# A change to a kernel

A Trainium2 kernel in Tile. Each change is traced through the code before it is run; then its result is given, and at the end why.

## The inputs

From the reference program:

~~~python
D_MODEL = 1024
BATCH = 1
SEQ = 1024
DEPTH = 2
DEC_BATCH = 8
DEC_SEQ = 8
PAST_LEN = 2048
PAGE_SIZE = 128
HEAD_DIM = 64
N_HEADS = 8
N_KV_HEADS = 2
GQA_GROUP = N_HEADS // N_KV_HEADS
D_ATTN = N_HEADS * HEAD_DIM
D_KV = N_KV_HEADS * HEAD_DIM
WINDOW = 128
BLOCK = 128
D_CONV = D_MODEL // 2
CONV_WIDTH = 31
POOL_WINDOWS = (2, 4, 8, 16)
N_POOL_GROUPS = len(POOL_WINDOWS)
POOL_GROUP_DIM = D_MODEL // N_POOL_GROUPS
POOL_BUF = max(POOL_WINDOWS) - 1
D_FF = -(-(8 * D_MODEL) // (3 * 256)) * 256
N_EVEN = (DEPTH + 1) // 2
N_ODD = DEPTH // 2
D_IN_EVEN = 2 * D_CONV + D_ATTN + 2 * D_KV
RMS_EPS = 1e-6
LN_EPS = 1e-5
NEG_INF = -1e30
kernel_name = 'hybrid_conv_swa_pool_decoder_step'
_drawn_inputs = setup_inputs
def setup_inputs(seed: int = 0) -> dict:
    key = jax.random.key(seed)
    ks = jax.random.split(key, 24)
    f32 = jnp.float32
    def nrm(k, shape, scale):
        return jax.random.normal(k, shape, f32) * scale
    win_buf = min(WINDOW, PAST_LEN)
    return {
        'x_prompt': nrm(ks[0], (BATCH, SEQ, D_MODEL), 1.0),
        'x_sample': nrm(ks[1], (DEC_BATCH, DEC_SEQ, D_MODEL), 1.0),
        'cache_conv': nrm(ks[2], (N_EVEN, DEC_BATCH, CONV_WIDTH - 1, D_CONV), 0.5),
        'cache_k': nrm(ks[3], (N_EVEN, DEC_BATCH, win_buf, N_KV_HEADS, HEAD_DIM), 1.0),
        'cache_v': nrm(ks[4], (N_EVEN, DEC_BATCH, win_buf, N_KV_HEADS, HEAD_DIM), 1.0),
        'state_pool': nrm(ks[5], (N_ODD, DEC_BATCH, POOL_BUF, D_MODEL), 1.0),
        'norm_mix': 1.0 + nrm(ks[6], (DEPTH, D_MODEL), 0.02),
        'norm_ffn': 1.0 + nrm(ks[7], (DEPTH, D_MODEL), 0.02),
        'w_in': nrm(ks[8], (N_EVEN, D_MODEL, D_IN_EVEN), D_MODEL ** -0.5),
        'q_norm': 1.0 + nrm(ks[9], (N_EVEN, HEAD_DIM), 0.02),
        'k_norm': 1.0 + nrm(ks[10], (N_EVEN, HEAD_DIM), 0.02),
        'sinks': nrm(ks[11], (N_EVEN, N_HEADS), 0.5),
        'w_dw': nrm(ks[12], (N_EVEN, CONV_WIDTH, D_CONV), CONV_WIDTH ** -0.5),
        'b_dw': nrm(ks[13], (N_EVEN, D_CONV), 0.02),
        'conv_norm_g': 1.0 + nrm(ks[14], (N_EVEN, D_CONV), 0.02),
        'conv_norm_b': nrm(ks[15], (N_EVEN, D_CONV), 0.02),
        'w_out': nrm(ks[16], (N_EVEN, D_CONV + D_ATTN, D_MODEL), (D_CONV + D_ATTN) ** -0.5),
        'w_pool': nrm(ks[17], (N_ODD, N_POOL_GROUPS, POOL_GROUP_DIM, POOL_GROUP_DIM), POOL_GROUP_DIM ** -0.5),
        'pool_scale': 1.0 + nrm(ks[18], (N_ODD, D_MODEL), 0.02),
        'w_gate': nrm(ks[19], (DEPTH, D_MODEL, D_FF), D_MODEL ** -0.5),
        'w_up': nrm(ks[20], (DEPTH, D_MODEL, D_FF), D_MODEL ** -0.5),
        'w_down': nrm(ks[21], (DEPTH, D_FF, D_MODEL), D_FF ** -0.5),
    }
def setup_inputs(seed=0):
    import zlib
    import numpy as np
    out = dict(_drawn_inputs(seed))
    spreads = {}
    factors = {'norm_ffn': 3.126,
     'q_norm': 25.55,
     'sinks': 165.458,
     'b_dw': 3.269,
     'conv_norm_g': 5.577,
     'conv_norm_b': 6.514,
     'pool_scale': 73.244}
    for name, (base, spread) in spreads.items():
        noise = np.random.default_rng([zlib.crc32(name.encode()), seed]).standard_normal(out[name].shape)
        drawn = base * np.exp(spread * noise) if base else spread * noise
        out[name] = __import__('jax').numpy.asarray(drawn.astype(out[name].dtype))
    for name, factor in factors.items():
        out[name] = (out[name] * factor).astype(out[name].dtype)
    return out
~~~

## The kernel

This version passes the check below.

~~~python
from collections import deque
from contextlib import ExitStack
import numpy as np
import concourse.bass as bass
import concourse.tile as tile
from concourse import mybir
from concourse.masks import make_identity
F32 = mybir.dt.float32
F32R = mybir.dt.float32r
BF16 = mybir.dt.bfloat16
AF = mybir.ActivationFunctionType
ALU = mybir.AluOpType
PSUM = bass.MemoryType.PSUM
P = 128
D = 1024
KT = D // P
SEQ = 1024
DEC = 8
NS = DEC * DEC
FF = 2816
FT = FF // P
CW = 31
HALO = CW - 1
CT = 4
HD = 64
NH = 8
WIN = 128
PB = 15
RMS_EPS = 1e-6
LN_EPS = 1e-5
NEG = -1e30
C0 = (0, 384, 768)
CWID = (384, 384, 320)
NC = 3
PC = (384, 384, 256)
HALF = (slice(0, 64), slice(64, 128))
IN_FIRST = ['a0', 'g0', 'k', 'a1', 'g1', 'v', 'q0', 'q1', 'q2', 'q3']
IN_FILL = ['a2', 'g2', 'a3', 'g3']
NB = 2
APART = (0, 3)
HEAD = (0, 2)
TAIL = (2, 0)
PRE = (False, True, True)
SS_PE = (False, True, True)
LATE = (False, False, False)
SQ_EARLY = (True, False, False)
EXTS_LATE = False
NT = 6
LAG = 4000.0
NORM_DVE = 0
CONV_LOW = 3000
POOL_LOW = 300
PRM = {}
def _prm_layout():
    at = 0
    for name, n in (('norm_mix', 2 * KT), ('norm_ffn', 2 * KT), ('pool_scale', KT), ('w_dw', CT * CW), ('b_dw', CT),
                    ('cn_g', CT), ('cn_b', CT), ('qg', 1), ('kg', 1), ('sinks', NH), ('sink_rows', 1), ('rcnt', 4 * 16)):
        PRM[name] = at
        at += n
    return at
NPRM = _prm_layout()
def _plan(layer):
    def mid(f):
        return [(n, layer, j) for j in range(f, f + NB) for n in ('gate', 'up')] + [('down', layer, j) for j in range(f, f + NB)]
    def apart(f, n):
        u, before = [], []
        for i in list(range(n)) * NC:
            g = f + i * NB
            gu = [(m, layer, j) for j in range(g, g + NB) for m in ('gate', 'up')]
            u += gu[:2] + before + gu[2:]
            before = [('down', layer, j) for j in range(g, g + NB)]
        return u + before
    h, t = HEAD[layer], TAIL[layer]
    u = apart(0, h) if h else []
    last = FT - t * NB
    for f in range(h * NB, last, NB):
        u += mid(f)
    if t:
        u += apart(last, t)
    return u
def _units():
    u = [('in', n) for n in IN_FIRST + IN_FILL]
    u += [('out', k) for k in range(KT)]
    return u + _plan(0) + [('pool', 0), ('pool', 1)] + _plan(1)
UNITS = _units()
def r32(ap):
    return ap.bitcast(F32)
class Paced:
    def __init__(self, engine, rate, fixed):
        self.engine, self.rate, self.fixed, self.t = engine, rate, fixed, 0.0
    def __getattr__(self, name):
        f = getattr(self.engine, name)
        def call(*a, **k):
            if name in ('matmul', 'transpose'):
                src = k.get('rhs', k.get('in_'))
                n = 1
                for d in (src.shape[1:] if name == 'matmul' else [P]):
                    n *= d
                self.t += n / 2.4 * (1 if src.dtype == F32R else 4) + 3
            else:
                n = 1
                for d in (k['out'] if 'out' in k else a[0]).shape[1:]:
                    n *= d
                self.t += n * self.rate + self.fixed
            return f(*a, **k)
        return call
class Weights:
    def __init__(self, nc, w_ap, raw_pool):
        self.nc, self.w, self.raw = nc, w_ap, raw_pool
        self.slots, self.kept = deque(), []
        self.loaded, self.next, self.ahead = deque(), 0, 1
    def add_pool(self, pool, n, name):
        self.slots.extend((pool, f"{name}{i}") for i in range(n))
    def load(self, convert=True):
        nc = self.nc
        if self.next >= len(UNITS):
            return
        slot = self.slots.popleft()
        pool, nm = slot
        raw = self.raw.tile([P, 1024], F32, tag="raw", name="raw")
        hi = pool.tile([P, 1024], F32R, tag=nm + "h", name="whi")
        lo = pool.tile([P, 1024], F32R, tag=nm + "l", name="wlo")
        nc.sync.dma_start(out=raw, in_=self.w[self.next])
        unit = UNITS[self.next]
        scale = 0.5 if unit[0] == 'in' and unit[1][0] == 'a' else 1.0
        if unit[0] != 'pool':
            self.slots.append(slot)
        else:
            self.kept.append(slot)
        self.loaded.append((hi, lo))
        self.next += 1
        def conv():
            self.S.activation(hi, raw, AF.Copy, scale=scale)
            if scale == 1.0:
                self.V.tensor_tensor(lo, raw, r32(hi), ALU.subtract)
            else:
                self.V.scalar_tensor_tensor(lo, raw, scale, r32(hi), ALU.mult, ALU.subtract)
        if not convert:
            return conv
        conv()
    def release(self):
        self.slots.extend(self.kept)
        self.kept = []
    def take(self, n):
        while len(self.loaded) < n + self.ahead and self.next < len(UNITS):
            self.load()
        return [self.loaded.popleft() for _ in range(n)]
class Act:
    def __init__(self, pool, c):
        w = CWID[c]
        self.hi, self.lo = [None, None], [None, None]
        for h in range(2):
            self.hi[h] = pool.tile([P, 4, w], F32R, tag=f"xh{c}{h}", name=f"xh{c}{h}")
            self.lo[h] = pool.tile([P, 4, w], F32R, tag=f"xl{c}{h}", name=f"xl{c}{h}")
    def __call__(self, kt):
        return self.hi[kt // 4][:, kt % 4, :], self.lo[kt // 4][:, kt % 4, :]
def body(tc, I, O):
    with ExitStack() as ctx:
        ctx.enter_context(tc.manual_schedule(engines={mybir.EngineType.PE}))
        _body(ctx, tc, I, O)
def _body(ctx, tc, I, O):
    nc = tc.nc
    V, S, T, G = Paced(nc.vector, 1.04, 65), Paced(nc.scalar, 0.85, 190), Paced(nc.tensor, 0, 0), nc.gpsimd
    cp = ctx.enter_context(tc.tile_pool(name="const", bufs=1))
    xp = ctx.enter_context(tc.tile_pool(name="xp", bufs=1))
    tp = ctx.enter_context(tc.tile_pool(name="tp", bufs=1))
    wraw = ctx.enter_context(tc.tile_pool(name="wraw", bufs=2))
    wa = ctx.enter_context(tc.tile_pool(name="wa", bufs=1))
    ps = ctx.enter_context(tc.tile_pool(name="ps", bufs=7, space=PSUM))
    st = ctx.enter_context(tc.tile_pool(name="st", bufs=1, space=PSUM))
    W = Weights(nc, I['w'], wraw)
    W.V, W.S = V, S
    W.add_pool(wa, 3, "wa")
    prm = cp.tile([P, NPRM], F32, name="prm")
    def pcol(name, i=0, n=1):
        return prm[:, PRM[name] + i:PRM[name] + i + n]
    def tmp():
        return tp.tile([P, 384], F32, tag="t", bufs=NT, name="t")
    def small(n):
        return tp.tile([P, 8], F32, tag="sm", bufs=8, name="sm")[:, :n]
    def bank():
        return ps.tile([P, 512], F32, tag="ps", name="ps")
    def sbank():
        return st.tile([P, 512], F32, tag="st", name="st")
    later, bg = [], deque()
    def flush():
        todo, later[:] = list(later), []
        for f in todo:
            f()
        pump()
    def pump(slack=0.0):
        while bg and V.t < T.t + slack:
            bg.popleft()()
        V.t = max(V.t, T.t - LAG)
    def low(n):
        return tc.high_priority(offset=-n)
    def mm3(out, pairs):
        n = len(pairs)
        for i, ((wh, wl), (xh, xl)) in enumerate(pairs):
            T.matmul(out=out, lhsT=wh, rhs=xh, start=i == 0, stop=False)
            T.matmul(out=out, lhsT=wh, rhs=xl, start=False, stop=False)
            T.matmul(out=out, lhsT=wl, rhs=xh, start=False, stop=i == n - 1)
        flush()
    def wcol(u, k):
        cs = slice(k * P, (k + 1) * P)
        return u[0][:, cs], u[1][:, cs]
    def split(dst, src):
        S.activation(dst[0], src, AF.Copy)
        V.tensor_tensor(dst[1], src, r32(dst[0]), ALU.subtract)
    def split_scaled(dst, src, g):
        S.activation(dst[0], src, AF.Identity, scale=g)
        V.scalar_tensor_tensor(dst[1], src, g, r32(dst[0]), ALU.mult, ALU.subtract)
    def rsqrt_of(r, p, w, e, then=None):
        r0 = tp.tile([P, 384], F32, tag="r0", bufs=1, name="r0")[:, :w]
        ev = (RMS_EPS, LN_EPS)[e]
        S.activation(r0, p, AF.Abs_reciprocal_sqrt, scale=-2.0, bias=eps[:, e:e + 1])
        S.activation(r, r0, AF.Square)
        def newton():
            V.scalar_tensor_tensor(r, p, -0.5 * ev, r, ALU.add, ALU.mult)
            V.scalar_tensor_tensor(r, r, 1.5, r0, ALU.add, ALU.mult)
            if then is not None:
                then()
        later.append(newton)
    class Norm:
        def __init__(self, c):
            self.c, self.w, self.n = c, CWID[c], 0
        def feed(self, src):
            if self.n == 0:
                self.sum = tp.tile([P, 384], F32, tag="ss", bufs=1, name="ss")[:, :self.w]
                S.activation(self.sum, src, AF.Square)
            else:
                q = tmp()[:, :self.w]
                S.activation(q, src, AF.Square)
                V.tensor_tensor(self.sum, self.sum, q, ALU.add)
            self.n += 1
        def on_pe(self, src):
            b = bank()[:, :self.w]
            for kt in range(KT):
                q = tmp()[:, :self.w]
                S.activation(q, src[:, kt, :], AF.Square)
                T.matmul(out=b, lhsT=ones_d, rhs=q, start=kt == 0, stop=kt == KT - 1)
            self.rs = tp.tile([P, 384], F32, tag=f"rs{self.c}", bufs=1, name="rs")[:, :self.w]
            rsqrt_of(self.rs, b, self.w, 0)
        def finish(self, then=None):
            self.rs = tp.tile([P, 384], F32, tag=f"rs{self.c}", bufs=1, name="rs")[:, :self.w]
            b = sbank()[:, :self.w]
            T.matmul(out=b, lhsT=ones_d, rhs=self.sum, start=True, stop=True)
            rsqrt_of(self.rs, b, self.w, 0, then)
    conv = tc.tile_pool(name="conv", bufs=1, side="right")
    cvp = conv.__enter__()
    acc = [cvp.tile([P, SEQ + NS], F32, tag=f"acc{i}", name=f"acc{i}") for i in range(CT)]
    convx = tc.tile_pool(name="convx", bufs=2, side="right")
    cxp = convx.__enter__()
    X = [Act(xp, c) for c in range(NC)]
    norms = [None] * NC
    Y = [None] * NC
    kv_pool = tc.tile_pool(name="kv", bufs=1)
    kvp = kv_pool.__enter__()
    kz = kvp.tile([P, 2, SEQ + NS], F32, name="kz")
    v_tok = kvp.tile([P, 9, P], F32, name="v_tok")
    x0_pool = tc.tile_pool(name="x0", bufs=1)
    x0p = x0_pool.__enter__()
    ones_d = cp.tile([P, P], F32, name="ones_d")
    V.memset(ones_d, -0.5 / D)
    eps = cp.tile([P, 2], F32, name="eps")
    V.memset(eps[:, 0:1], RMS_EPS)
    V.memset(eps[:, 1:2], LN_EPS)
    ones_h = cp.tile([P, P], F32, name="ones_h")
    V.memset(ones_h, 0.0)
    V.memset(ones_h[0:HD, 0:HD], -0.5 / HD)
    V.memset(ones_h[HD:P, HD:P], -0.5 / HD)
    ident = cp.tile([P, P], F32, name="ident")
    make_identity(nc, ident)
    ones_v = cp.tile([P, P], F32, name="ones_v")
    V.memset(ones_v, -0.5 / 512)
    x0, w0 = [], []
    for c in range(NC):
        x0.append(x0p.tile([P, KT, CWID[c]], F32, tag=f"x0{c}", name=f"x0{c}"))
        for k in range(0, KT, 2):
            nc.sync.dma_start(out=x0[c][:, k:k + 2, :], in_=I[f'x{c}'][:, k:k + 2, :])
            if c == 0 and k == 0:
                G.dma_start(out=prm, in_=I['prm'])
            if c == 0 and k in (0, 4, 6):
                w0.append(W.load(False))
    G.memset(kz[HD:P, 0, :], 0.0)
    G.memset(kz[0:HD, 1, :], 0.0)
    for kt in range(KT):
        if kt in (1, 4):
            w0.pop(0)()
        split_scaled(X[0](kt), x0[0][:, kt, :], pcol('norm_mix', kt))
    def squares(c):
        norms[c] = Norm(c)
        if not SS_PE[c]:
            for kt in range(KT):
                norms[c].feed(x0[c][:, kt, :])
    def measure(c):
        def scale():
            for kt in range(KT):
                V.tensor_tensor(x0[c][:, kt, :], x0[c][:, kt, :], norms[c].rs, ALU.mult)
                split_scaled(X[c](kt), x0[c][:, kt, :], pcol('norm_mix', kt))
        if SS_PE[c]:
            norms[c].on_pe(x0[c])
        else:
            norms[c].finish()
        if PRE[c]:
            later.append(scale)
    def scaled(b, c):
        if PRE[c]:
            return b
        t = tmp()[:, :CWID[c]]
        V.tensor_tensor(t, b, norms[c].rs, ALU.mult)
        return t
    V.tensor_scalar(pcol('qg'), pcol('qg'), HD ** -0.5, None, ALU.mult)
    def conv_taps(ct, e, es, t0, t1, then=None):
        s = acc[ct][:, SEQ:].rearrange("p (b t) -> p b t", b=DEC)
        left[ct] += CW
        def tap(k):
            left[ct] -= 1
            wk = pcol('w_dw', ct * CW + k)
            todo = [(acc[ct][:, t0:t1], e[:, t0 + k:t1 + k])]
            if t1 == SEQ:
                todo.append((s, es[:, :, k:k + DEC]))
            for dst, src in todo:
                if k == 0:
                    V.tensor_scalar(dst, src, wk, pcol('b_dw', ct), ALU.mult, ALU.add)
                else:
                    V.scalar_tensor_tensor(dst, src, wk, dst, ALU.mult, ALU.add)
        for k in range(CW):
            bg.append(lambda k=k: tap(k))
        if then is not None:
            bg.append(then)
    ln_done = [False] * NC
    left = [0] * CT
    def take_y(c):
        if Y[c] is None:
            Y[c] = Act(xp, c)
    def ln_start(c):
        w = CWID[c]
        cs = slice(C0[c], C0[c] + w)
        mb = bank()[:, :w]
        for ct in range(CT):
            T.matmul(out=mb, lhsT=ones_v, rhs=acc[ct][:, cs], start=ct == 0, stop=ct == CT - 1)
        def center():
            sqs = []
            for ct in range(CT):
                V.scalar_tensor_tensor(acc[ct][:, cs], mb, 2.0, acc[ct][:, cs], ALU.mult, ALU.add)
                sq = tmp()[:, :w]
                S.activation(sq, acc[ct][:, cs], AF.Square)
                sqs.append(sq)
            later.append(lambda: var(sqs))
        def var(sqs):
            vb = bank()[:, :w]
            for ct in range(CT):
                T.matmul(out=vb, lhsT=ones_v, rhs=sqs[ct], start=ct == 0, stop=ct == CT - 1)
            r = tp.tile([P, 384], F32, tag="r", bufs=1, name="r")[:, :w]
            rsqrt_of(r, vb, w, 1, lambda: out(r))
        def out(r):
            ts = []
            take_y(c)
            for ct in range(CT):
                t = tmp()[:, :w]
                V.tensor_tensor(t, acc[ct][:, cs], r, ALU.mult)
                S.activation(t, t, AF.Silu, scale=pcol('cn_g', ct), bias=pcol('cn_b', ct))
                ts.append(t)
            for ct in range(CT):
                split(Y[c](4 + ct), ts[ct])
            ln_done[c] = True
        later.append(center)
    def project(u, c):
        b = bank()[:, :CWID[c]]
        mm3(b, [(wcol(u, k), X[c](k)) for k in range(KT)])
        return b
    class Glu:
        def __init__(self, ct):
            self.ct = ct
            while ct > 1 and left[ct - 2]:
                if bg:
                    bg.popleft()()
                else:
                    flush()
            self.e = cxp.tile([P, HALO + SEQ], F32, tag="ext", bufs=2, name="ext")
            self.es = cxp.tile([P, DEC, HALO + DEC], F32, tag="exts", bufs=2, name="exts")
            V.memset(self.e[:, 0:HALO], 0.0)
            G.dma_start(out=self.es[:, :, 0:HALO], in_=I['cconv'][:, ct])
            self.u = W.take(2)
        def a(self, c):
            self.b = project(self.u[0], c)
        def g(self, c):
            b, bg_ = self.b, project(self.u[1], c)
            if self.ct == 0 and c == 0:
                measure(0)
            later.append(lambda: self.out(c, b, bg_))
        def out(self, c, b, bg_):
            e, es, w = self.e, self.es, CWID[c]
            th = tmp()[:, :w]
            S.activation(th, scaled(bg_, c), AF.Tanh, scale=0.5)
            ar = scaled(b, c)
            pump(1300.0)
            V.scalar_tensor_tensor(e[:, HALO + C0[c]:HALO + C0[c] + PC[c]], th[:, :PC[c]], 1.0, ar[:, :PC[c]], ALU.add, ALU.mult)
            if c == 2:
                V.scalar_tensor_tensor(es[:, :, HALO:], th[:, 256:320].rearrange("p (b t) -> p b t", b=DEC), 1.0,
                                       ar[:, 256:320].rearrange("p (b t) -> p b t", b=DEC), ALU.add, ALU.mult)
            if self.ct in APART:
                conv_taps(self.ct, e, es, C0[c], C0[c] + PC[c],
                          (lambda: later.append(lambda: ln_start(c))) if self.ct == 3 else None)
            elif c == 2:
                conv_taps(self.ct, e, es, 0, SEQ)
            if c == 2:
                G.dma_start(out=O['conv_p'][:, self.ct], in_=e[:, SEQ:])
                G.dma_start(out=O['conv_s'][:, self.ct], in_=es[:, :, DEC:])
    def head_norm(b, c, dsts, g):
        w = CWID[c]
        us, sq = scaled(b, c), tmp()[:, :w]
        S.activation(sq, us, AF.Square)
        def fin():
            m = sbank()[:, :w]
            T.matmul(out=m, lhsT=ones_h, rhs=sq, start=True, stop=True)
            r = tp.tile([P, 384], F32, tag="r", bufs=1, name="r")[:, :w]
            def out():
                for rows, dst in dsts:
                    V.scalar_tensor_tensor(dst, us[rows], g[rows], r[rows], ALU.mult, ALU.mult)
            rsqrt_of(r, m, w, 0, out)
        later.append(fin)
    def values(b, c):
        w = CWID[c]
        if PRE[c]:
            vt = tmp()[:, :w]
            S.activation(vt, b, AF.Copy)
        else:
            vt = scaled(b, c)
        if c == 2:
            G.dma_start(out=O['v_p'], in_=vt[:, 128:256])
            G.dma_start(out=O['v_s'], in_=vt[:, 256:320])
        def fin():
            tb = bank()
            nf = PC[c] // P
            for j in range(nf):
                T.transpose(out=tb[:, j * P:(j + 1) * P], in_=vt[:, j * P:(j + 1) * P], identity=ident)
            S.activation(v_tok[:, 3 * c:3 * c + nf, :], tb[:, :nf * P].rearrange("p (j d) -> p j d", d=P), AF.Copy)
            if c == 2:
                tb = bank()
                T.transpose(out=tb[0:NS, 0:P], in_=vt[:, 256:320], identity=ident)
                S.activation(v_tok[0:NS, 8, :], tb[0:NS, 0:P], AF.Copy)
        later.append(fin)
    def heads(name, u, c):
        b = project(u, c)
        w, o = CWID[c], C0[c]
        if name == 'k':
            head_norm(b, c, [(HALF[kv], kz[HALF[kv], kv, o:o + w]) for kv in range(2)], pcol('kg'))
        elif name == 'v':
            values(b, c)
        else:
            head_norm(b, c, [(slice(0, P), q_sb[:, int(name[1]), o:o + w])], pcol('qg'))
    gl = Glu(0)
    u, = W.take(1)
    for c in range(NC):
        gl.a(c)
        if c == 0:
            squares(0)
        if c + 1 < NC and SQ_EARLY[c + 1]:
            squares(c + 1)
        gl.g(c)
        if c + 1 < NC and not SQ_EARLY[c + 1]:
            squares(c + 1)
        if c + 1 < NC and not LATE[c + 1]:
            measure(c + 1)
        if c == 0:
            w0.pop(0)()
        heads('k', u, c)
        if c + 1 < NC and LATE[c + 1]:
            measure(c + 1)
            flush()
    flush()
    x0_pool.__exit__(None, None, None)
    att = tc.tile_pool(name="att", bufs=1)
    ap = att.__enter__()
    q_sb = ap.tile([P, 4, SEQ + NS], F32, name="q_sb")
    bias = ap.tile([P, NH, 2 * P], BF16, name="bias")
    bias_s = ap.tile([P, 4, 192], BF16, name="bias_s")
    for i in range(2):
        bt = ap.tile([P, 4, 256], F32, tag="P", bufs=2, name="P")
        nc.sync.dma_start(out=bt, in_=I['bias'][:, 4 * i:4 * i + 4])
        S.activation(bias[:, 4 * i:4 * i + 4], bt, AF.Copy)
    bt = ap.tile([P, 4, 256], F32, tag="P", bufs=2, name="P")
    nc.sync.dma_start(out=bt[:, :, :192], in_=I['bias_s'])
    S.activation(bias_s, bt[:, :, :192], AF.Copy)
    qbd = ap.tile([P, DEC, 2, 32], F32, name="qbd")
    G.memset(qbd, 0.0)
    for name in IN_FIRST[3:]:
        if name[0] == 'a':
            gl = Glu(int(name[1]))
            for c in range(NC):
                gl.a(c)
                gl.g(c)
        elif name[0] != 'g':
            u, = W.take(1)
            for c in range(NC):
                heads(name, u, c)
    fill = deque()
    for ct in (2, 3):
        gl = []
        def open_glu(ct=ct, gl=gl):
            gl.append(Glu(ct))
        for c in range(NC):
            def fa(c=c, gl=gl, open_glu=open_glu):
                if not gl:
                    open_glu()
                gl[0].a(c)
            fill.append(fa)
            fill.append(lambda c=c, gl=gl: gl[0].g(c))
    def filler():
        if fill:
            fill.popleft()()
        else:
            flush()
    G.dma_start(out=O['k_old'], in_=I['ck_nat'])
    G.dma_start(out=O['v_old'], in_=I['cv_nat'])
    ck = ap.tile([P, DEC, P], F32, tag="P", bufs=2, name="P")
    nc.sync.dma_start(out=ck, in_=I['ck'])
    cv = ap.tile([P, DEC, P], F32, tag="PT", bufs=2, name="PT")
    nc.sync.dma_start(out=cv, in_=I['cv'])
    filler()
    filler()
    k_new = ap.tile([P, P], F32, name="k_new")
    for kv, rows in enumerate(HALF):
        G.dma_start(out=O['k_p'][rows], in_=kz[rows, kv, SEQ - P:SEQ])
        G.dma_start(out=O['k_s'][rows], in_=kz[rows, kv, SEQ:])
        S.activation(k_new[rows, 0:NS], kz[rows, kv, SEQ:], AF.Copy)
        S.activation(k_new[rows, NS:], kz[rows, kv, 0:P - NS], AF.Copy)
    def softmax(pt, m, sink, n, w):
        es_, den = small(4), small(4)
        V.tensor_scalar(m, m, -1.0, None, ALU.mult)
        V.tensor_tensor(es_, m, sink, ALU.add)
        for g in range(n):
            S.activation(pt[:, g, :w], pt[:, g, :w], AF.Exp, bias=m[:, g:g + 1], accum_out=den[:, g:g + 1])
        S.activation(es_, es_, AF.Exp)
        def over():
            V.tensor_tensor(den, den, es_, ALU.add)
            V.reciprocal(den, den)
            for g in range(n):
                if g < NORM_DVE:
                    V.tensor_scalar(pt[:, g, :w], pt[:, g, :w], den[:, g:g + 1], None, ALU.mult)
                else:
                    S.activation(pt[:, g, :w], pt[:, g, :w], AF.Identity, scale=den[:, g:g + 1])
        later.append(over)
    for kv in range(2):
        rows = slice(kv * HD, kv * HD + HD)
        V.tensor_copy(qbd[rows, :, kv, :].rearrange("p b (g t) -> p b g t", g=4),
                      q_sb[rows, :, SEQ:].rearrange("p g (b t) -> p b g t", b=DEC))
    p_s = ap.tile([P, 4, 192], F32, tag="P", bufs=2, name="P")
    m_s = small(4)
    for t in range(4):
        b = bank()
        for bb in range(2):
            T.matmul(out=b[bb * 64:bb * 64 + 64, 0:P], lhsT=qbd[:, 2 * t + bb].rearrange("p v r -> p (v r)"),
                     rhs=ck[:, 2 * t + bb, :], start=True, stop=True)
        T.matmul(out=b[:, P:2 * P], lhsT=qbd[:, 2 * t:2 * t + 2].rearrange("p b v r -> p (b v r)"), rhs=k_new,
                 start=True, stop=True)
        V.tensor_tensor_reduce(out=p_s[:, t, 0:192], in0=b[:, 0:192], in1=bias_s[:, t, :], scale=1.0, scalar=pcol('sink_rows'),
                               op0=ALU.add, op1=ALU.max, accum_out=m_s[:, t:t + 1])
    softmax(p_s, m_s, pcol('sink_rows').broadcast_to([P, 4]), 4, 192)
    filler()
    pts = ap.tile([P, 2, 512], F32, tag="PT", bufs=2, name="PT")
    tb, tb2 = bank(), bank()
    for t in range(4):
        T.transpose(out=tb[:, t * P:(t + 1) * P], in_=p_s[:, t, 0:P], identity=ident)
        T.transpose(out=tb2[0:NS, t * P:(t + 1) * P], in_=p_s[:, t, P:192], identity=ident)
    S.activation(pts[:, 0, :], tb, AF.Copy)
    V.tensor_copy(pts[0:NS, 1, :], tb2[0:NS, :])
    def sample_out():
        av = bank()
        for b in range(DEC):
            T.matmul(out=av[:, b * 64:b * 64 + 64], lhsT=cv[:, b, :], rhs=pts[:, 0, b * 64:b * 64 + 64], start=b == 0,
                     stop=False, skip_group_check=True)
        T.matmul(out=av, lhsT=v_tok[0:NS, 8, :], rhs=pts[0:NS, 1, :], start=False, stop=True, skip_group_check=True)
        for kv in range(2):
            rows = slice(kv * HD, kv * HD + HD)
            src = av[rows, :].rearrange("p (b v g t) -> p v g b t", b=DEC, v=2, g=4)[:, kv]
            dst = q_sb[rows, :, SEQ:].rearrange("p g (b t) -> p g b t", b=DEC)
            for g in range(4):
                S.activation(dst[:, g], src[:, g], AF.Copy)
    steps = [(n, gp) for n in range(8) for gp in range(2)]
    probs, pts_of, avs = {}, {}, {}
    def scores(i):
        n, gp = steps[i]
        nk = P if n == 0 else 2 * P
        pt = probs[i] = ap.tile([P, 4, 256], F32, tag="P", bufs=2, name="P")
        m = small(4)
        for gi in range(2):
            g = 2 * gp + gi
            b = bank().rearrange("p (v k) -> p v k", v=2)
            T.matmul(out=b[:, :, :nk], lhsT=q_sb[:, g, n * P:(n + 1) * P], rhs=kz[:, :, (n + 1) * P - nk:(n + 1) * P],
                     start=True, stop=True)
            for kv in range(2):
                V.tensor_tensor_reduce(out=pt[:, 2 * gi + kv, :nk], in0=b[:, kv, :nk], in1=bias[:, 2 * g + kv, 256 - nk:],
                                       scale=1.0, scalar=pcol('sinks', 2 * g + kv), op0=ALU.add, op1=ALU.max,
                                       accum_out=m[:, 2 * gi + kv:2 * gi + kv + 1])
        softmax(pt, m, pcol('sinks', gp * 4, 4), 4, nk)
    def turn(i):
        n, gp = steps[i]
        pt = probs.pop(i)
        ptt = pts_of[i] = ap.tile([P, 2, 2, 2, P], F32, tag="PT", bufs=2, name="PT")
        for j in range(1 if n == 0 else 2):
            tb = bank()
            for x in range(4):
                T.transpose(out=tb[:, x * P:(x + 1) * P], in_=pt[:, x, j * P:(j + 1) * P], identity=ident)
            S.activation(ptt[:, j], tb.rearrange("p (g v q) -> p v g q", g=2, v=2), AF.Copy)
    def values_out(i):
        n, gp = steps[i]
        nh = 1 if n == 0 else 2
        if gp == 0:
            avs[n] = bank()
        ptt, av = pts_of.pop(i), avs[n]
        for j in range(nh):
            for kv, rows in enumerate(HALF):
                T.matmul(out=av[rows, gp * 256:gp * 256 + 256], lhsT=v_tok[:, n + 1 - nh + j, rows],
                         rhs=ptt[:, j, kv].rearrange("p g q -> p (g q)"), start=j == 0, stop=j == nh - 1,
                         skip_group_check=True)
        if gp == 1:
            S.activation(q_sb[:, :, n * P:(n + 1) * P], av.rearrange("p (g q) -> p g q", g=4), AF.Copy)
    scores(0)
    filler()
    sample_out()
    scores(1)
    def attn_split(c):
        take_y(c)
        src = q_sb[:, :, C0[c]:C0[c] + CWID[c]]
        split((Y[c].hi[0], Y[c].lo[0]), src)
    for i in range(16):
        if i != 15:
            filler()
        if i == 14:
            attn_split(0)
        turn(i)
        if i + 2 < 16:
            scores(i + 2)
        values_out(i)
    while fill:
        filler()
    attn_split(1)
    attn_split(2)
    convx.__exit__(None, None, None)
    att.__exit__(None, None, None)
    kv_pool.__exit__(None, None, None)
    rp = ctx.enter_context(tc.tile_pool(name="res", bufs=1))
    wb = ctx.enter_context(tc.tile_pool(name="wb", bufs=1))
    W.add_pool(wb, 3, "wb")
    W.ahead = 2
    res = []
    for c in range(NC):
        r = rp.tile([P, KT, CWID[c]], F32, name=f"res{c}")
        nc.sync.dma_start(out=r, in_=I[f'x{c}'])
        res.append(r)
    def kblock(units, src, c, after=None):
        for o in range(KT):
            b = bank()[:, :CWID[c]]
            mm3(b, [(wcol(u, o), src(j)) for j, u in enumerate(units)])
            V.tensor_tensor(res[c][:, o, :], b, res[c][:, o, :], ALU.add)
            if after is not None:
                after(c, o)
    def feed(c, o, gname, goff):
        if o == 0:
            norms[c] = Norm(c)
            X[c] = Act(xp, c)
        split_scaled(X[c](o), res[c][:, o, :], pcol(gname, goff + o))
        norms[c].feed(res[c][:, o, :])
    ua = W.take(3)
    for c in range(NC):
        kblock(ua, Y[c], c)
    while bg or any(left):
        if bg:
            bg.popleft()()
        else:
            flush()
    W.ahead = 0
    uc = W.take(5)
    W.ahead = 2
    for c in range(NC):
        while not ln_done[c]:
            flush()
        kblock(uc, lambda j, c=c: Y[c](3 + j), c, after=lambda c, o: later.append(lambda: feed(c, o, 'norm_ffn', 0)))
        if c < NC - 1:
            later.append(lambda c=c: later.append(norms[c].finish))
    flush()
    flush()
    conv.__exit__(None, None, None)
    hp = ctx.enter_context(tc.tile_pool(name="h", bufs=1, side="right"))
    def gate_up(ug, uu, h, j, c):
        w = CWID[c]
        bg = bank()[:, :w]
        mm3(bg, [(wcol(ug, k), X[c](k)) for k in range(KT)])
        if not hasattr(norms[c], 'rs'):
            norms[c].finish()
            flush()
        rs = norms[c].rs
        t, t2 = tmp()[:, :w], tmp()[:, :w]
        V.tensor_tensor(t, bg, rs, ALU.mult)
        S.activation(t, t, AF.Silu)
        bu = bank()[:, :w]
        mm3(bu, [(wcol(uu, k), X[c](k)) for k in range(KT)])
        V.tensor_tensor(t2, bu, rs, ALU.mult)
        V.tensor_tensor(t, t, t2, ALU.mult)
        split((h[0][:, j, :w], h[1][:, j, :w]), t)
    def hidden(i):
        return [hp.tile([P, NB, 384], F32R, tag=f"h{n}{i}", name=f"h{n}{i}") for n in 'hl']
    def hsrc(h, c):
        return lambda j: (h[0][:, j, :CWID[c]], h[1][:, j, :CWID[c]])
    def ffn(layer, before, after, done):
        def apart(n, final):
            wait = []
            for c in range(NC):
                if not final:
                    before(c)
                for b in range(n):
                    h = hidden(len(seen) % 2)
                    seen.append(h)
                    for j in range(NB):
                        gate_up(*W.take(2), h, j, c)
                        if wait:
                            wait.pop()()
                    def finish(h=h, c=c, b=b):
                        last = final and b == n - 1
                        kblock(W.take(NB), hsrc(h, c), c, after=after if last else None)
                        if last:
                            done(c)
                    wait.append(finish)
            wait.pop()()
        seen = []
        head, tail = HEAD[layer], TAIL[layer]
        if head:
            apart(head, False)
        else:
            for c in range(NC):
                before(c)
        end = FT // NB - tail
        for b in range(head, end):
            hs = [hidden(c) for c in range(NC)]
            last = not tail and b == end - 1
            for j in range(NB):
                ug, uu = W.take(2)
                for c in range(NC):
                    gate_up(ug, uu, hs[c], j, c)
            ud = W.take(NB)
            for c in range(NC):
                kblock(ud, hsrc(hs[c], c), c, after=after if last else None)
                if last:
                    done(c)
        if tail:
            apart(tail, True)
    hist = [hp.tile([P, 16 + PB + 384], F32, name=f"hist{i}") for i in range(2)]
    for t in hist:
        V.memset(t[:, 0:16], 0.0)
    ext = [t[:, 16:] for t in hist]
    halo = hp.tile([P, KT, PB], F32, name="halo")
    V.memset(halo, 0.0)
    def sums(e, g, n):
        cur, wd = e, 1
        for lev in range(g + 1):
            lo = PB - (2 ** (g + 1) - 2 * wd)
            nx = ptmp()
            if len(e.shape) == 3:
                nx = nx[:, :DEC * (PB + n)].rearrange("p (b t) -> p b t", b=DEC)
                V.tensor_tensor(nx[:, :, lo:], cur[:, :, lo:], cur[:, :, lo - wd:PB + n - wd], ALU.add)
            else:
                V.tensor_tensor(nx[:, lo:PB + n], cur[:, lo:PB + n], cur[:, lo - wd:PB + n - wd], ALU.add)
            cur, wd = nx, 2 * wd
        return cur, 1.0 / wd
    def pool_in(c):
        norms[c].finish()
        flush()
        X[c] = Act(xp, c)
        with low(POOL_LOW):
            r = norms[c].rs
            n = PC[c]
            for kt in range(KT):
                g = kt // 2
                gain = pcol('norm_mix', KT + kt)
                e, d = ext[kt % 2], ptmp()
                V.tensor_copy(e[:, 0:PB], halo[:, kt, :])
                V.scalar_tensor_tensor(e[:, PB:PB + n], res[c][:, kt, :n], gain, r[:, :n], ALU.mult, ALU.mult)
                V.tensor_copy(halo[:, kt, :], e[:, n:n + PB])
                s, inv = ptmp(), 0.5 / 2 ** g
                w = 2 * 2 ** g
                if g == 0:
                    V.tensor_tensor(s[:, PB:PB + n], e[:, PB:PB + n], e[:, PB - 1:PB - 1 + n], ALU.add)
                else:
                    V.tensor_tensor_scan(s[:, 0:PB + n], e[:, 0:PB + n], hist[kt % 2][:, 16 - w:16 - w + PB + n], 0.0,
                                         ALU.add, ALU.subtract)
                V.scalar_tensor_tensor(d[:, 0:n], s[:, PB:PB + n], inv, e[:, PB:PB + n], ALU.mult, ALU.subtract)
                if c == 0:
                    t = small16()
                    V.tensor_tensor(t, s[:, PB:PB + 16], pcol('rcnt', 16 * g, 16), ALU.mult)
                    V.tensor_tensor(d[:, 0:16], t, e[:, PB:PB + 16], ALU.subtract)
                if c == 2:
                    es = ptmp()[:, :DEC * (PB + DEC)].rearrange("p (b t) -> p b t", b=DEC)
                    G.dma_start(out=es[:, :, 0:PB], in_=I['spool'][:, kt])
                    V.scalar_tensor_tensor(es[:, :, PB:], res[c][:, kt, 256:].rearrange("p (b t) -> p b t", b=DEC), gain,
                                           r[:, 256:].rearrange("p (b t) -> p b t", b=DEC), ALU.mult, ALU.mult)
                    s, inv = sums(es, g, DEC)
                    V.scalar_tensor_tensor(d[:, 256:320].rearrange("p (b t) -> p b t", b=DEC), s[:, :, PB:], inv,
                                           es[:, :, PB:], ALU.mult, ALU.subtract)
                    G.dma_start(out=O['pool_s'][:, kt], in_=es[:, :, DEC:])
                split(X[c](kt), d[:, :CWID[c]])
            if c == 2:
                G.dma_start(out=O['pool_p'], in_=halo)
    def small16():
        return hp.tile([P, 16], F32, tag="s16", bufs=2, name="s16")
    def ptmp():
        return hp.tile([P, 400], F32, tag="pt", bufs=4, name="pt")
    up = []
    def pool_mix(c):
        d = X[c]
        for o in range(KT):
            g = o // 2
            b = bank()[:, :CWID[c]]
            mm3(b, [(wcol(up[g // 2], ((g % 2) * 2 + k) * 2 + o % 2), d(2 * g + k)) for k in range(2)])
            V.scalar_tensor_tensor(res[c][:, o, :], b, pcol('pool_scale', o), res[c][:, o, :], ALU.mult, ALU.add)
            feed(c, o, 'norm_ffn', KT)
        if c == NC - 1:
            W.release()
    def feed_sq(c, o):
        if o == 0:
            norms[c] = Norm(c)
        norms[c].feed(res[c][:, o, :])
    def emit_y(c, o):
        if o % 2 == 1:
            nc.sync.dma_start(out=O[f'y{c}'][:, o - 1:o + 1, :], in_=res[c][:, o - 1:o + 1, :])
    ffn(0, lambda c: None, feed_sq, lambda c: later.append(lambda: pool_in(c)))
    flush()
    up.extend(W.take(2))
    ffn(1, pool_mix, emit_y, lambda c: None)
_OUT = {'conv_p': (P, CT, HALO), 'conv_s': (P, CT, DEC, HALO), 'k_p': (P, P), 'v_p': (P, P), 'k_s': (P, NS), 'v_s': (P, NS),
        'k_old': (DEC, 120, P), 'v_old': (DEC, 120, P), 'pool_p': (P, KT, PB), 'pool_s': (P, KT, DEC, PB),
        'y0': (P, KT, 384), 'y1': (P, KT, 384), 'y2': (P, KT, 320)}
def layout(inp):
    f = np.float32
    A = {}
    x = np.concatenate([inp['x_prompt'][0], inp['x_sample'].reshape(NS, D)], 0)
    xt = x.T.reshape(KT, P, SEQ + NS).transpose(1, 0, 2)
    for c in range(NC):
        A[f'x{c}'] = xt[:, :, C0[c]:C0[c] + CWID[c]]
    def kcols(w):
        return w.reshape(KT, P, P).transpose(1, 0, 2).reshape(P, KT * P)
    w_in = inp['w_in'][0]
    w_out = inp['w_out'][0]
    heads = w_out[512:].reshape(2, 4, HD, D)
    units = []
    for u in UNITS:
        if u[0] == 'in':
            n = u[1]
            if n[0] == 'a':
                w = w_in[:, int(n[1]) * P:int(n[1]) * P + P]
            elif n[0] == 'g':
                w = w_in[:, 512 + int(n[1]) * P:512 + int(n[1]) * P + P]
            elif n[0] == 'q':
                j = int(n[1])
                w = np.concatenate([w_in[:, 1024 + j * HD:1024 + (j + 1) * HD], w_in[:, 1024 + (4 + j) * HD:1024 + (5 + j) * HD]], 1)
            elif n == 'k':
                w = w_in[:, 1536:1664]
            else:
                w = w_in[:, 1664:1792]
            units.append(kcols(w))
        elif u[0] == 'out':
            k = u[1]
            units.append(heads[:, k].reshape(P, D) if k < 4 else w_out[(k - 4) * P:(k - 3) * P])
        elif u[0] in ('gate', 'up'):
            w = inp['w_gate' if u[0] == 'gate' else 'w_up'][u[1]]
            units.append(kcols(w[:, u[2] * P:(u[2] + 1) * P]))
        elif u[0] == 'down':
            units.append(inp['w_down'][u[1]][u[2] * P:(u[2] + 1) * P])
        else:
            w = inp['w_pool'][0][2 * u[1]:2 * u[1] + 2]
            units.append(w.reshape(2, 2, P, 256).transpose(2, 0, 1, 3).reshape(P, 1024))
    A['w'] = np.stack(units)
    def cols(v):
        return v.reshape(-1, P).T
    prm = np.zeros((P, NPRM), f)
    def put(name, a):
        prm[:, PRM[name]:PRM[name] + a.shape[1]] = a
    put('norm_mix', cols(inp['norm_mix']))
    put('norm_ffn', cols(inp['norm_ffn']))
    put('pool_scale', cols(inp['pool_scale']))
    put('w_dw', inp['w_dw'][0].reshape(CW, CT, P).transpose(2, 1, 0).reshape(P, CT * CW))
    put('b_dw', cols(inp['b_dw']))
    put('cn_g', cols(inp['conv_norm_g']))
    put('cn_b', cols(inp['conv_norm_b']))
    put('qg', np.tile(inp['q_norm'][0], 2)[:, None])
    put('kg', np.tile(inp['k_norm'][0], 2)[:, None])
    put('sinks', np.tile(inp['sinks'][0].reshape(2, 4).T.reshape(1, NH), (P, 1)))
    put('sink_rows', np.tile(np.repeat(inp['sinks'][0], DEC), 2)[:, None])
    pos = np.arange(16)
    put('rcnt', np.tile(np.concatenate([1.0 / np.minimum(w, pos + 1) for w in (2, 4, 8, 16)]).astype(f)[None], (P, 1)))
    A['prm'] = prm
    slopes = np.array([2.0 ** -(h + 1) for h in range(NH)])
    i, j = np.arange(P)[:, None], np.arange(2 * P)[None]
    dist = P + i - j
    ok = (dist >= 0) & (dist < WIN)
    by_g = slopes.reshape(2, 4).T.reshape(1, NH, 1)
    A['bias'] = np.where(ok[:, None], -by_g * dist[:, None], NEG).astype(f)
    bs = np.full((4, 2, NH, DEC, 192), NEG, f)
    t = np.arange(DEC)[:, None]
    for tl in range(4):
        for bb in range(2):
            b = 2 * tl + bb
            dist = np.full((DEC, 192), -1.0)
            dist[:, :P] = P + t - np.arange(P)[None]
            dist[:, P + b * DEC:P + (b + 1) * DEC] = t - np.arange(DEC)[None]
            ok = (dist >= 0) & (dist < WIN)
            bs[tl, bb] = np.where(ok[None], -slopes[:, None, None] * dist[None], NEG)
    A['bias_s'] = bs.reshape(4, P, 192).transpose(1, 0, 2)
    A['cconv'] = inp['cache_conv'][0].reshape(DEC, HALO, CT, P).transpose(3, 2, 0, 1)
    ck, cv = inp['cache_k'][0].reshape(DEC, WIN, P), inp['cache_v'][0].reshape(DEC, WIN, P)
    A['ck'] = ck.transpose(2, 0, 1)
    A['cv'] = cv.transpose(1, 0, 2)
    A['ck_nat'] = ck[:, DEC:]
    A['cv_nat'] = cv[:, DEC:]
    A['spool'] = inp['state_pool'][0].reshape(DEC, PB, KT, P).transpose(3, 2, 0, 1)
    return {k: np.ascontiguousarray(v) for k, v in A.items()}
def unlayout(r):
    y = np.concatenate([r['y0'], r['y1'], r['y2']], 2)
    y = y.transpose(2, 1, 0).reshape(SEQ + NS, D)
    c = np.ascontiguousarray
    def kv_s(old, new):
        new = new.T.reshape(DEC, DEC, P)
        return c(np.concatenate([old, new], 1).reshape(1, DEC, WIN, 2, HD))
    return (c(y[:SEQ].reshape(1, SEQ, D)), c(y[SEQ:].reshape(DEC, DEC, D)),
            c(r['conv_p'].transpose(2, 1, 0).reshape(1, 1, HALO, 512)),
            c(r['k_p'].T.reshape(1, 1, WIN, 2, HD)), c(r['v_p'].T.reshape(1, 1, WIN, 2, HD)),
            c(r['pool_p'].transpose(2, 1, 0).reshape(1, 1, PB, D)),
            c(r['conv_s'].transpose(2, 3, 1, 0).reshape(1, DEC, HALO, 512)),
            kv_s(r['k_old'], r['k_s']), kv_s(r['v_old'], r['v_s']),
            c(r['pool_s'].transpose(2, 3, 1, 0).reshape(1, DEC, PB, D)))
def kernel(**inputs):
    import concourse.bacc as bacc
    from concourse.bass_utils import run_bass_kernel_spmd
    arrays = layout({k: np.asarray(v) for k, v in inputs.items()})
    nc = bacc.Bacc("TRN2", target_bir_lowering=False, num_devices=1)
    ins = {k: nc.dram_tensor(k, a.shape, F32, kind="ExternalInput").ap() for k, a in arrays.items()}
    outs = {k: nc.dram_tensor("o_" + k, s, F32, kind="ExternalOutput").ap() for k, s in _OUT.items()}
    with tile.TileContext(nc) as tc:
        body(tc, ins, outs)
    r = run_bass_kernel_spmd(nc, [arrays], core_ids=[0])
    return unlayout({k: r.results[0]["o_" + k] for k in _OUT})
~~~

## The check

Each version is built for the chip and then run in the instruction-level simulator with its race detector on. The run must end, and the outputs must be finite and agree with the reference within bounds. A version can fail by a data race, a semaphore race, a deadlock, NaN or inf, wrong values, a read of memory that it has not written, or a refusal by the build. The simulator fills memory that was never written with NaN and refuses most reads of bytes that still belong to an earlier tile. Tile gives a tile its slot at its first write; tiles of one tag take their slots in the order in which the code first writes them, while other ready work may be reordered; a deadlock over slots is found when the kernel is built. The race detector takes semaphore waits and drains, with what follows from them, as order. Queue order serves between TensorE's matmuls and transposes, except in the row-tile case below; on another engine it does not order a compute instruction's write after an earlier compute instruction's read, whatever the distance. It also counts as data races, when nothing orders them, two engines on one PSUM bank and 32-partition quadrant, reads included; two matmuls from different row tiles of one tiling mode into one bank and quadrant; and two Pool instructions in which different Q7 cores both read or both write the same 16 partitions, the cores being counted from each operand's start partition. A wait on an engine's compute instruction covers its earlier compute instructions. Most reads of SBUF or PSUM bytes last written under another tensor's name are refused, padding included.

## Change 1, to the kernel above

~~~diff
--- before.py
+++ after.py
@@ -62,26 +62,30 @@
 def _plan(layer):
     def mid(f):
         return [(n, layer, j) for j in range(f, f + NB) for n in ('gate', 'up')] + [('down', layer, j) for j in range(f, f + NB)]
-    def apart(f, n):
+    def apart(f, n, early):
         u, before = [], []
         for i in list(range(n)) * NC:
             g = f + i * NB
             gu = [(m, layer, j) for j in range(g, g + NB) for m in ('gate', 'up')]
-            u += gu[:2] + before + gu[2:]
+            if early and i == 0:
+                u += before + gu
+            else:
+                u += gu[:2] + before + gu[2:]
             before = [('down', layer, j) for j in range(g, g + NB)]
         return u + before
     h, t = HEAD[layer], TAIL[layer]
-    u = apart(0, h) if h else []
+    u = apart(0, h, True) if h else []
     last = FT - t * NB
     for f in range(h * NB, last, NB):
         u += mid(f)
     if t:
-        u += apart(last, t)
+        u += apart(last, t, False)
     return u
 def _units():
     u = [('in', n) for n in IN_FIRST + IN_FILL]
     u += [('out', k) for k in range(KT)]
-    return u + _plan(0) + [('pool', 0), ('pool', 1)] + _plan(1)
+    first = _plan(0)
+    return u + first[:-NB] + [('pool', 0), ('pool', 1)] + first[-NB:] + _plan(1)
 UNITS = _units()
 def r32(ap):
     return ap.bitcast(F32)
@@ -705,12 +709,13 @@
         return [hp.tile([P, NB, 384], F32R, tag=f"h{n}{i}", name=f"h{n}{i}") for n in 'hl']
     def hsrc(h, c):
         return lambda j: (h[0][:, j, :CWID[c]], h[1][:, j, :CWID[c]])
-    def ffn(layer, before, after, done):
-        def apart(n, final):
-            wait = []
+    def ffn(layer, before, after, done, pending=()):
+        def apart(n, final, wait):
             for c in range(NC):
                 if not final:
                     before(c)
+                    if wait:
+                        wait.pop()()
                 for b in range(n):
                     h = hidden(len(seen) % 2)
                     seen.append(h)
@@ -724,11 +729,11 @@
                         if last:
                             done(c)
                     wait.append(finish)
-            wait.pop()()
-        seen = []
+            return wait
+        seen = [None] * layer
         head, tail = HEAD[layer], TAIL[layer]
         if head:
-            apart(head, False)
+            apart(head, False, pending).pop()()
         else:
             for c in range(NC):
                 before(c)
@@ -746,7 +751,7 @@
                 if last:
                     done(c)
         if tail:
-            apart(tail, True)
+            return apart(tail, True, [])
     hist = [hp.tile([P, 16 + PB + 384], F32, name=f"hist{i}") for i in range(2)]
     for t in hist:
         V.memset(t[:, 0:16], 0.0)
@@ -825,10 +830,9 @@
     def emit_y(c, o):
         if o % 2 == 1:
             nc.sync.dma_start(out=O[f'y{c}'][:, o - 1:o + 1, :], in_=res[c][:, o - 1:o + 1, :])
-    ffn(0, lambda c: None, feed_sq, lambda c: later.append(lambda: pool_in(c)))
-    flush()
+    pending = ffn(0, lambda c: None, feed_sq, lambda c: later.append(lambda: pool_in(c)))
     up.extend(W.take(2))
-    ffn(1, pool_mix, emit_y, lambda c: None)
+    ffn(1, pool_mix, emit_y, lambda c: None, pending)
 _OUT = {'conv_p': (P, CT, HALO), 'conv_s': (P, CT, DEC, HALO), 'k_p': (P, P), 'v_p': (P, P), 'k_s': (P, NS), 'v_s': (P, NS),
         'k_old': (DEC, 120, P), 'v_old': (DEC, 120, P), 'pool_p': (P, KT, PB), 'pool_s': (P, KT, DEC, PB),
         'y0': (P, KT, 384), 'y1': (P, KT, 384), 'y2': (P, KT, 320)}
~~~

### Trace

1. The diff, hunk by hunk.
 - `_plan.apart` gains `early`. With `early` and `i == 0` the order is `before + gu`, otherwise `gu[:2] + before + gu[2:]`. Only layer 1's head passes True.
 - `_units` puts `('pool', 0), ('pool', 1)` ahead of the last `NB` = 2 units of layer 0, which are down projections.
 - `ffn.apart` takes `wait` from its caller. In the non-final form it pops `wait` after `before(c)`. It returns `wait` instead of draining it.
 - `seen = [None] * layer` shifts the parity of the tags `h{n}{i}` for layer 1.
 - The head calls `apart(head, False, pending).pop()()`. The tail returns its undrained list.
 - At the bottom, `flush()` goes, and `pending` crosses from layer 0 to layer 1.
 - Everything that the moved `finish` reaches moves too, among it weight slots, `res[2]`, `norms[2]`, the tags `ss`, `rs2`, `xh2*`, and PSUM `st`.

2. Weight order at the seam. Layer 0 has `TAIL` 2, so `last` = 22 - 4 = 18 and the tail runs i = 0,1,0,1,0,1. The code takes gate/up for j = 0, runs the waiting `finish` (two downs), then takes gate/up for j = 1. This matches `gu[:2] + before + gu[2:]`. The last `finish` (c = 2, b = 1) stays in `wait`. Next, `up.extend(W.take(2))` takes the two pool units, which `first[:-NB] + pool` now places there. After `pool_mix(0)` the popped `finish` takes two, and these are `first[-NB:]`. The order agrees.

3. Weight order inside layer 1. For c = 0, b = 0, `wait` is empty after the pop, so j = 0 and j = 1 take four units in a row; the plan gives `before` = [] then `gu`. For b = 1 the plan is `gu[:2] + before + gu[2:]`, and the code pops after j = 0. For c = 1, `pool_mix(1)` runs, the pop takes two downs, then b = 0 takes four; the plan is `before + gu`. The last `.pop()()` takes the final downs. This closes.

4. Weight slots. There are six, and two go to `kept` for the pool units until `W.release()` at c = 2. Four remain. `take(2)` with `ahead` = 2 keeps two in use and two loaded, so four suffice. No slot is reused ahead of a user that comes later in the code.

5. Hidden tiles. Layer 0's sixth `hidden` uses index 5 % 2 = 1, and the pending `finish` holds that one. Layer 1 starts with `len(seen)` = 1, so its first tile has index 1 too. Is it written before the old one is read? `wait.pop()()` stands ahead of the `for b` loop, so the down matmuls come first in the code. After that indices 0, 1, 0 follow in alternation, each one consumed one block later. It closes.

6. Does `pool_mix(0)` find its input? `done(0)` queues `pool_in(0)` when the `finish` for c = 0, b = 1 runs, during c = 1, b = 0. The next `mm3` calls `flush()`, which runs it. `pool_in(1)` runs likewise during c = 2. So `X[0]` and `X[1]` hold the pooled tiles before `pool_mix(0)`. Only `pool_in(2)` has moved past `pool_mix(0)`.

7. Now the `ss` tag. `Norm.feed` at `n == 0` writes `tp.tile([P, 384], F32, tag="ss", bufs=1, name="ss")`. There is one slot, so two sums cannot live together. Each sum ends with its last reader, the matmul in `finish`: `T.matmul(out=b, lhsT=ones_d, rhs=self.sum, start=True, stop=True)`. The question is whether each sum's `finish` is still issued before the next sum is first written.

8. By hand, from the top of layer 1.
 - `before(0)` is `pool_mix(0)`. At o = 0 `feed(0, 0, ...)` sets `norms[0] = Norm(0)` and writes its `ss`. For o = 1..7 the sum is added to. No line of `pool_mix` calls `finish`.
 - `wait.pop()()` runs `kblock(..., 2, after=feed_sq)`. At o = 0 `feed_sq` sets `norms[2] = Norm(2)` and the Square writes a second `ss` tile. Its slot still belongs to `norms[0].sum`.
 - The loop ends and `done(2)` queues `pool_in(2)`.
 - `gate_up(..., 0, 0)` issues its gate `mm3`, whose closing `flush()` runs `pool_in(2)`. That calls `norms[2].finish()`, a TensorE matmul that reads `norms[2].sum`.
 - Only after that `mm3` returns does `if not hasattr(norms[c], 'rs')` hold for the fresh `norms[0]`, and `norms[0].finish()` issues the matmul that reads `norms[0].sum`.

9. Could the scheduler swap the two finishing matmuls? `body` enters `tc.manual_schedule(engines={mybir.EngineType.PE})`, so TensorE keeps the order of the code. The Trainium skill, on TensorE, also states that matmuls run in program order and that only weight loads are pulled ahead. The matmul for `norms[2]` therefore stands in front of the one for `norms[0]`.

10. Could the second sum take the slot first? Tiles of one tag are first written in code order, so `norms[0].sum` comes first. Could something free it earlier? Its release depends on every accessor, the later matmul included. Neither the `flush()` calls inside the pending `kblock` nor the entries they run finish `norms[0]`: `later` holds Newton steps and pool work for other chunks.

11. The cycle is then: the `norms[2].finish` matmul needs `norms[2].sum`; that sum's first write needs the only `ss` slot; the slot needs the `norms[0].finish` matmul; and that one stands behind the `norms[2].finish` matmul on TensorE. In the old order `pool_in(2)` had been flushed before `pool_mix(0)` began, so the sums were disjoint.

12. The remaining seams. At c = 1 and c = 2 the popped `finish` has `after=None`, so no sum is fed between `pool_mix(c)` and its `finish`; these are clean. `X[2]` is replaced by `pool_in(2)` after all layer 0 readers of chunk 2 were issued. `up` is filled before `pool_mix(0)`. `res[2]` receives its last down block before `pool_in(2)` reads it.

13. Weighing. Unit order, hidden tags, weight slots and pool inputs all agree. The single-buffered `ss` tile is held open for chunk 0 across the whole life of chunk 2's sum, against a fixed TensorE order. This does not depend on timing, so the forecast is a slot deadlock that the build should find, before any value is computed.

Verdict before the run: it deadlocks (chance of passing: 3 in 100).

### Result

The version deadlocked.

~~~text
DeadlockException: Deadlock detected!
Tile ss_10784 (needed by I-10785, InstActivation from kernel.py::109) is waiting for a slot of tag 'ss' (without tag= or offset=, a tile's tag is its name) of pool 'tp' (bufs=1); all of that tag's slots are held by ss_10671.
Tile t_10860 (needed by I-10861, InstActivation from kernel.py::109) is waiting for a slot of tag 't' (without tag= or offset=, a tile's tag is its name) of pool 'tp' (bufs=6); all of that tag's slots are held by t_10794, t_10805, t_10816, t_10827, t_10838, t_10849.
Tile whi_11115 (needed by I-11118, InstActivation from kernel.py::109) is waiting for a slot of tag 'wb1h' of pool 'wb' (bufs=1); all of that tag's slots are held by whi_10771.
Tile raw_11186 (needed by I-11189, InstDMACopy from kernel.py::127) is waiting for a slot of tag 'raw' (without tag= or offset=, a tile's tag is its name) of pool 'wraw' (bufs=2); all of that tag's slots are held by raw_11114, raw_11180.
Tile whi_11181 (needed by I-11184, InstActivation from kernel.py::109) is waiting for a slot of tag 'wa1h' of pool 'wa' (bufs=1); all of that tag's slots are held by whi_10866.
If the tiles on a line above must be live at the same time, raise bufs= for their tag or give some of them another tag.
  line 944, in kernel: with tile.TileContext(nc) as tc:
~~~

## Trying a fix

Steps 8 to 11 found this fault: `ss_10784` is `norms[2].sum`, and `ss_10671`, holding the one `ss` slot, is `norms[0].sum`. The six `t` tiles, weights and raws queue behind. Issuing the head's `finish` before the popped block restores the order without another buffer.

~~~diff
--- before.py
+++ after.py
@@ -716,4 +716,5 @@
                     before(c)
                     if wait:
+                        norms[c].finish()
                         wait.pop()()
                 for b in range(n):
~~~

The matmul that reads `norms[0].sum` now precedes the first write of `norms[2].sum`, so the cycle opens. Its Newton step is flushed by the first `mm3` of the popped block, which frees `st` and `r0` before `norms[2].finish`; `gate_up` finds `rs` present. No space is added. With four weight slots still rotating in order, the remaining risk is a slot or ordering fault that the build had not reached. Chance of passing: 88 in 100.

The patched version passed the check.

The run confirms that finishing the sum ahead of the popped block lets the build and check pass; it was not run on a chip. The patch cures the fault and keeps the deferral. It gives up issuing that block ahead of the sum's matmul. The added line also acts at chunks 1 and 2, where step 12 finds no overlapping sums; limiting it to chunk 0 is untested.

## Why change 1 failed

The rule is that a tile of a `bufs=1` tag can be first written only after the last use of the tile that holds the slot. If that use is a TensorE instruction, it must not stand behind one that needs the new tile. The tag comes from `Norm.feed`, the fixed order from `manual_schedule`. In the passing kernel draining the last `finish` inside `ffn(0, ...)` protected these lines: `pool_in(2)` was queued by then, and the `flush()` after it ran `pool_in(2)` before `pool_mix(0)` opened its sum.

On a chip. The build stops while the instructions are being ordered, so no program exists and nothing reaches a chip.

The trace in hindsight. Step 8, with the fixed order of step 9 and the slot rule of step 10, decided it, and the message settles that `ss` is the tag, with one holder and one waiter. Recounted: `last` = 18, six weight slots with two kept, sixth hidden tile at index 1, layer 1 starting at index 1; all agree. The closings on unit order, hidden tags and weight slots fit the patched version, which leaves those lines untouched and passes. One aside in step 10 is off: during the pending `kblock` `later` is empty, since `done(2)` queues `pool_in(2)` only after that block and the earlier entries have been flushed. That nothing there finishes `norms[0]` holds all the same.

To carry over. When a change defers a block past the start of the next stage, list every tag whose slots the two can fill together. Then check, in the fixed TensorE order, that the last use of the tile that holds a slot neither is nor waits for an instruction that stands behind one that needs the tile waiting for that slot.
